# A change to a kernel

A Trainium2 kernel in Tile. Each change is traced through the code before it is run; then its result is given, and at the end why.

## The inputs

From the reference program:

~~~python
D_MODEL = 1024
BATCH = 1
SEQ = 1024
DEPTH = 2
N_MIXERS = 2
HEAD_DIM_A = 64
DIL_GROUPS = ((128, 1), (512, 4), (2048, 16))
HEADS_PER_GROUP_A = 6
N_HEADS_A = HEADS_PER_GROUP_A * len(DIL_GROUPS)
WIDTH_A = N_HEADS_A * HEAD_DIM_A
N_BUCKETS = 32
T5_MAX_DISTANCE = 1024
N_HEADS_B = 16
QK_NOPE_DIM = 64
QK_ROPE_DIM = 32
V_HEAD_DIM = 64
Q_LORA_RANK = 256
KV_LORA_RANK = 128
WIDTH_B = N_HEADS_B * V_HEAD_DIM
IN_B = Q_LORA_RANK + KV_LORA_RANK + QK_ROPE_DIM + WIDTH_B
ROPE_THETA = 10000.0
Q_BLOCK = 128
DEPTH_A = (DEPTH + N_MIXERS - 1) // N_MIXERS
DEPTH_B = DEPTH // N_MIXERS
DEEPNORM_ALPHA = (2.0 * DEPTH) ** 0.25
DEEPNORM_BETA = (8.0 * DEPTH) ** -0.25
LN_EPS = 1e-5
RMS_EPS = 1e-6
NEG_INF = -1e30
DA_HEADS = 4
DA_QK_DIM = 64
DA_V_DIM = 2 * DA_QK_DIM
DA_ROT_DIM = DA_QK_DIM // 4
ROPE_THETA_2 = 500000.0
RET_HEADS = 4
RET_QK_DIM = 32
RET_V_DIM = 2 * RET_QK_DIM
RET_THETA = 10000.0
RET_CHUNK = 128
POOL_GROUPS = 4
POOL_DIM = 64
IN_WIDTH = 2560
D_FF = 2816
def setup_inputs(seed=0):
    out = dict(first_inputs(seed))
    for name, value in second_inputs(seed + 1).items():
        if name != "x":
            out[name + "_2"] = value
    return out
def setup_inputs(seed=0):
    import zlib
    import numpy as np
    out = dict(_drawn_inputs(seed))
    spreads = {}
    factors = {'rel_bias': 8.0, 'ada_b': 8.0, 'b_q_norm': 8.0, 'b_w_uq': 7.866, 'b_kv_norm': 8.0}
    for name, (base, spread) in spreads.items():
        noise = np.random.default_rng([zlib.crc32(name.encode()), seed]).standard_normal(out[name].shape)
        drawn = base * np.exp(spread * noise) if base else spread * noise
        out[name] = __import__('jax').numpy.asarray(drawn.astype(out[name].dtype))
    for name, factor in factors.items():
        out[name] = (out[name] * factor).astype(out[name].dtype)
    return out
~~~

## The kernel

This version passes the check below. Parts that the changes do not touch are left out, as marked.

~~~python
import itertools
import math
from contextlib import ExitStack, contextmanager
import numpy as np
import concourse.bass as bass
import concourse.bacc as bacc
import concourse.tile as tile
from concourse import bass_utils, mybir
from concourse.masks import make_identity
F32 = mybir.dt.float32
F32R = mybir.dt.float32r
I32 = mybir.dt.int32
# ... lines 13 to 17 left out
P = 128
S = 1024
D = 1024
NT = 8
# ... lines 22 to 26 left out
HB = 16
# ... lines 28 to 30 left out
def host_constants():
# ... lines 32 to 50 left out
    pos = np.arange(S, dtype=f)
# ... lines 52 to 86 left out
class UT:
    def __init__(self, k, name):
        self.hi = [k.ut.tile([P, 4, KT, P], F32R, tag=f"uh{h}", name=f"uh{h}_{name}") for h in range(2)]
        self.lo = [k.ut.tile([P, 4, KT, P], F32R, tag=f"ul{h}", name=f"ul{h}_{name}") for h in range(2)]
# ... lines 91 to 94 left out
class Pools:
    def __init__(self, rest, tags):
        self.rest, self.tags = rest, tags
    def tile(self, shape, dtype, **kw):
        return self.tags.get(kw.get("tag"), self.rest).tile(shape, dtype, **kw)
class TagPool:
    def __init__(self, k, ctx, name, bufs, side):
        self.k, self.ctx, self.name, self.bufs, self.side, self.pools = k, ctx, name, bufs, side, {}
    def reserve(self, *tags):
        for t in tags:
            self.pools[t] = self.k.pool(self.ctx, f"{self.name}_{t}", bufs=self.bufs, side=self.side)
    def tile(self, shape, dtype, **kw):
        t = kw.get("tag") or kw["name"]
        if t not in self.pools:
            self.reserve(t)
        return self.pools[t].tile(shape, dtype, **kw)
PASSES = ((1, 0), (0, 0), (0, 1))
class Kern:
    def __init__(self, nc, tc, ins, out):
# ... lines 114 to 117 left out
        self.ps = Pools(None, {})
# ... lines 119 to 122 left out
    def tr(self, *args):
        ins = self.nc.tensor.transpose(*args)
        if self.pin:
            self.tc.keep_in_program_order(ins)
    def nm(self, s):
        self.n += 1
        return f"{s}_{self.n}"
    def pool(self, ctx, name, bufs=1, space=None, side="left"):
        kw = {} if space is None else {"space": space}
        if space != DRAM:
            kw["side"] = side
        return ctx.enter_context(self.tc.tile_pool(name=self.nm(name), bufs=bufs, **kw))
    def tags(self, ctx, name, bufs=1, side="left"):
        return TagPool(self, ctx, name, bufs, side)
    def psum(self, ctx, left="", right=""):
        for side, tags in (("left", left), ("right", right)):
            for t in tags:
                self.ps.tags[t] = self.pool(ctx, "ps" + t, space=PSUM, side=side)
    def pp(self, tag, bufs, shape=None):
        return self.ps.tile(shape or [P, 512], F32, tag=tag, bufs=bufs, name=self.nm(tag))
    def raw(self, shape=None):
        return self.wr.tile(shape or [P, 1024], F32, tag="wr", bufs=5, name=self.nm("wr"))
# ... lines 145 to 152 left out
    def wsplit(self, hi, lo, raw, eng=None, cut=1, act=False):
        (self.nc.scalar.copy if act else self.nc.vector.tensor_copy)(hi, raw)
        n = hi.shape[-1] // cut
        for c in range(cut):
            cs = slice(c * n, (c + 1) * n)
            (eng or self.nc.gpsimd).tensor_tensor(lo[..., cs], raw[..., cs], hi[..., cs].bitcast(F32), OP.subtract)
    def bcast_load(self, dst, row):
        self.nc.sync.dma_start(dst, row.partition_broadcast(P))
    def load_w(self, pool, w, c0, n, kts=KT, tag="w", bufs=None, dve=0, cut=1):
# ... lines 162 to 165 left out
        for k0 in range(0, kts, step):
            m = min(step, kts - k0)
            r = self.raw([P, step, n])
# ... lines 169 to 186 left out
    def gemm_T_half(self, w, ut, half, ps, cols=slice(0, P), kts=range(KT)):
# ... lines 188 to 191 left out
    def gemm_N(self, ps, w, cols, lhs, kts=KT):
# ... lines 193 to 198 left out
    def transposes(self, dst, src, n):
        for k in range(n):
            self.tr(dst[:, k], src[:, k * P:(k + 1) * P], self.ident)
# ... lines 202 to 207 left out
    def rsqrt(self, y, v, pool, src=None, mul=1.0, eps=0.0):
# ... lines 209 to 214 left out
        if v.shape[-1] == 1 and len(v.shape) == 2:
# ... lines 216 to 218 left out
            for _ in range(3):
# ... lines 220 to 223 left out
        for _ in range(3):
# ... lines 225 to 230 left out
    def rms_rstd(self, src, n, eps, junk, pool):
        nc = self.nc
        srcs = src if isinstance(src, list) else [src]
        sums = [pool.tile([P, 1], F32, tag="ss", bufs=4, name=self.nm("ss")) for _ in srcs]
# ... lines 235 to 243 left out
    def setup(self, ctx):
# ... lines 245 to 248 left out
        self.dr = self.pool(ctx, "dram", space=DRAM)
        self.ident = self.cp.tile([P, P], F32, name="ident")
        make_identity(nc, self.ident)
        self.xs = [self.dr.tile([S, D], F32, name=f"xs{j}") for j in range(2)]
        self.modd = self.dr.tile([4, 1024], F32, name="modd")
    def transposed_columns(self, dst, rows_ap, nrow, pool):
# ... lines 255 to 257 left out
        ps = self.pp("t", 2)
        self.tr(ps[:, :nrow], t, self.ident[:nrow, :nrow])
        nc.vector.tensor_copy(dst, ps[:, :nrow])
    def phase_A(self, x_in):
        nc, i = self.nc, self.i
        with ExitStack() as ctx:
# ... lines 264 to 266 left out
            tvd = self.dr.tile([18, 512], F32, name="tvd")
            tbd = self.dr.tile([18, P, 512], F32, name="tbd")
            self.psum(ctx, "tg")
            with ExitStack() as c0:
                tp = self.tags(c0, "a0", side="right")
# ... lines 272 to 296 left out
                for g in range(3):
                    ps = self.pp("x", 3)
                    self.mm(ps[:6, :], rb[:, g * 6:(g + 1) * 6], oh[:, g, :], start=True, stop=True)
                    tvs.append(tp.tile([6, 512], F32, tag="tv", bufs=3, name=self.nm("tv")))
# ... lines 301 to 312 left out
                for kt in range(KT):
                    for j in range(2):
                        r = self.raw()
# ... lines 316 to 319 left out
                        else:
                            nc.vector.scalar_tensor_tensor(acc[:, j], r, cs[:, kt:kt + 1], acc[:, j], OP.mult, OP.add)
                for c0 in (0, WA, 2 * WA):
                    self.ready[c0] = self.load_w(self.wp, i["a_w_in"][0], c0, P, dve=1 - c0)
                mp = self.pp("m", 1, [16, P])
                for c in range(16):
                    self.mm(mp, cz[:, c * 16:c * 16 + 16], acc[:, c // 8, c % 8 * P:(c % 8 + 1) * P],
                            start=(c == 0), stop=(c == 15))
                row = tp.tile([16, P], F32, name="row")
                nc.vector.tensor_copy(row, mp)
                mt = self.pp("t", 2)
                self.tr(mt[:, :16], row, self.ident[:16, :16])
                nc.vector.tensor_tensor(mc, mc, mt[:, :16], OP.add)
                for t in range(4, NT):
                    self.tc.keep_in_program_order(load_x(t))
                for h in range(2):
                    if h:
                        for t in range(4, NT):
                            turn_x(t)
                    for kt in range(KT):
                        xm = tp.tile([P, 512], F32, tag="xm", bufs=4, name=self.nm("xm"))
                        nc.vector.tensor_scalar(xm, xT[h][:, kt], mc[:, 8 + kt:9 + kt], mc[:, kt:kt + 1], OP.mult, OP.add)
                        nc.scalar.activation(ut.hi[h][:, :, kt], xT[h][:, kt], AF.Identity,
                                             bias=mc[:, kt:kt + 1], scale=mc[:, 8 + kt:9 + kt])
                        eng = nc.gpsimd if kt % 3 == 2 else nc.vector
                        eng.tensor_tensor(ut.lo[h][:, :, kt], xm.rearrange("p (t n) -> p t n", n=P),
                                          ut.hi[h][:, :, kt].bitcast(F32), OP.subtract)
                for g in range(3):
                    nc.sync.dma_start(tvd[g * 6:(g + 1) * 6, :], tvs[g])
                    nc.sync.dma_start(tbd[g * 6:(g + 1) * 6],
                                      tvd[g * 6:(g + 1) * 6, None, :].to_broadcast([6, P, 512]))
            c1 = ExitStack()
            self.psum(c1, "", "so")
            ag = self.tags(ctx, "ag")
# ... lines 354 to 360 stand in the diff
            groups = [(hp, g) for hp in range(3) for g in range(3)]
            qkv, os = {}, {}
            fills = [self.dil_project(lp, ut, w_in, *grp, qkv) for grp in groups]
            sgs = {}
            gates = {grp: self.dil_gate(lp, ut, w_in, *grp, sgs) for grp in groups}
            gate_w = lambda hp, g: 3 * WA + g * 384 + hp * P
            self.w_in, self.order = w_in, []
            for hp, g in groups:
                if hp and g == 0:
                    self.order += [gate_w(hp - 1, gg) for gg in range(3)]
                self.order += [j * WA + g * 384 + hp * P for j in range(3)]
            self.order += [gate_w(2, g) for g in range(3)]
            for n, _ in enumerate(fills[0]):
                self.pin = n >= 5
            mods = self.mod_jobs(lp, cs, ((0, 2), (1, 0), (1, 1), (1, 2)))
            more, pend = [], []
            def fill(n):
                while n and more:
                    if next(more[0], self) is self:
                        more.pop(0)
                    else:
                        n -= 1
            def step(job, n):
                if job:
                    job.scores()
                if pend:
                    pend[0].transpose()
                fill(n)
                if pend:
                    pend.pop().values()
                if job:
                    pend.append(job)
            for j, (hp, g) in enumerate(groups):
# ... lines 394 to 402 stand in the diff
                done = 0
                for m, job in enumerate(jobs):
# ... lines 405 to 425 stand in the diff
        w = self.next_w(c0)
        self.next_w(c0, 1)
        ps = [self.pp("g", 2) for _ in range(2)]
        sg = sgs[hp, g] = lp.tile([P, S], F32, tag="sg", bufs=2, name=self.nm("sg"))
        for h in range(2):
            for k0 in (0, 4):
                self.gemm_T_half(w, ut, h, ps[h], kts=range(k0, k0 + 4))
                if k0:
                    th = lp.tile([P, 512], F32, tag="xs", bufs=3, name=self.nm("th"))
                    self.silu2(sg[:, h * 512:(h + 1) * 512], ps[h], th)
                yield
# ... lines 437 to 445 stand in the diff
        nc.sync.dma_start(yT[c0:c0 + P, :], sg)
        yield
    def mod_jobs(self, lp, cs, jobs):
        nc, i = self.nc, self.i
        accs, rows = {}, {}
        def load(slot, layer, part, kt):
            rows[slot, kt] = r = self.raw()
            nc.sync.dma_start(r, i["ada_w"][layer, kt * P:(kt + 1) * P, part * 1024:(part + 1) * 1024])
        def weigh(slot, kt):
            r = rows.pop((slot, kt))
            if kt == 0:
                accs[slot] = r
            acc = accs[slot]
            if kt == 0:
                w = nc.vector.tensor_scalar(acc, r, cs[:, 0:1], None, OP.mult)
            else:
                w = nc.vector.scalar_tensor_tensor(acc, r, cs[:, kt:kt + 1], acc, OP.mult, OP.add)
            self.tc.keep_in_program_order(w)
        def reduce(slot, layer, part):
            ab = self.raw([1, 1024])
            nc.sync.dma_start(ab, i["ada_b"][layer, None, part * 1024:(part + 1) * 1024])
            for q in range(2):
                qs = slice(q * 512, (q + 1) * 512)
                ps = self.pp("t", 2)
                self.mm(ps[:1], self.ones, accs[slot][:, qs], start=True, stop=True)
                if part == 1:
                    nc.vector.scalar_tensor_tensor(ab[:, qs], ps[:1], 1.0, ab[:, qs], OP.add, OP.add)
                else:
                    nc.vector.tensor_tensor(ab[:, qs], ps[:1], ab[:, qs], OP.add)
            nc.sync.dma_start(self.modd[slot, None, :], ab)
        def taps(l):
            rows[l] = self.raw([2 * NCT, 4, P])
            nc.sync.dma_start(rows[l][:, 0:3], i["conv_w_2"][l].rearrange("j (c p) -> c j p", p=P))
            nc.sync.dma_start(rows[l][:, 3], i["conv_b_2"][l].rearrange("(c p) -> c p", p=P))
        def turn(l):
            ps = self.pp("t", 2, [P, 4, P])
            for j in range(4):
                self.tr(ps[:, j, :2 * NCT], rows[l][:, j], self.ident[:2 * NCT, :2 * NCT])
            nc.vector.tensor_copy(self.cw[l], ps[:, :, :2 * NCT])
        self.cw = [self.cp.tile([P, 4, 2 * NCT], F32, name=f"cw{l}") for l in range(2)]
        for slot, job in enumerate(jobs):
            for kt in range(KT + 1):
# ... lines 488 to 491 left out
                yield
            for _ in range(3):
                yield
            reduce(slot, *job)
            yield
        for l in range(2):
            taps(l)
            yield
        for _ in range(3):
            yield
        for l in range(2):
            turn(l)
            yield
    def dil_project(self, lp, ut, w_in, hp, g, res):
        nc = self.nc
        dil = DILS[g]
        c0 = g * 384 + hp * P
# ... lines 509 to 512 left out
        hl = S // dil // 2
        halves = [slice(0, hl), slice(hl, 2 * hl)]
        out = res[hp * 3 + g] = []
        def project(c, h, evac, tag):
            w = self.next_w(c)
            self.next_w(c, 1)
            ps = self.pp(tag, 2)
            for k0 in (0, 4):
                self.gemm_T_half(w, ut, h, ps, kts=range(k0, k0 + 4))
                if k0:
                    evac(h, perm(ps))
                yield
        def tiles(*names):
            return [lp.tile([P, S], F32R, tag=n, bufs=2, name=self.nm(n)) for n in names]
        def split_q(q):
            def evac(h, ps):
                for r, o, t in zip(rows, rows[::-1], q):
                    nc.scalar.copy(flat(t[r])[:, :, halves[h]], ps[r])
                for r, o, t in zip(rows, rows[::-1], q):
                    nc.vector.tensor_tensor(flat(t[o])[:, :, halves[h]], ps[r],
                                            flat(t[r])[:, :, halves[h]].bitcast(F32), OP.subtract)
            return evac
        def split_k(k, low):
            def evac(h, ps):
                for r, t in zip(rows, k):
                    nc.scalar.copy(flat(t[r])[:, :, halves[h]], ps[r])
                for r, o, t, u in zip(rows, rows[::-1], k, low):
                    for d in (r, o):
                        nc.vector.tensor_tensor(flat(u[d])[:, :, halves[h]], ps[r],
                                                flat(t[r])[:, :, halves[h]].bitcast(F32), OP.subtract)
                for r, o, t in zip(rows, rows[::-1], k):
                    nc.scalar.copy(flat(t[o])[:, :, halves[h]], ps[r])
            return evac
        rows = [slice(a * 64, a * 64 + 64) for a in range(2)]
# ... lines 547 to 553 stand in the diff
        for j, h in order if first else sorted(order):
            yield from project(j * WA + c0, h, evacs[j], "t" if first and (j, h) == (2, 0) else "g")
        vh = lp.tile([P, NT, P], F32R, tag="vh", bufs=2, name=self.nm("vh"))
        vl = lp.tile([P, NT, P], F32R, tag="vl", bufs=2, name=self.nm("vl"))
        out.append((vh, vl))
        for h in range(2):
            tp = self.pp("t", 2, [P, 4, P])
            self.transposes(tp, vt[:, h * 512:(h + 1) * 512], 4)
            self.split(vh[:, h * 4:h * 4 + 4], vl[:, h * 4:h * 4 + 4], tp)
        yield
    def dil_batches(self, lp, hp, g, tbd, std, qkv, os):
        nc = self.nc
        dil = DILS[g]
        kern = self
        def perm(ap):
            return ap.rearrange("p (i d) -> p d i", d=dil)
        def flat(ap):
            return ap.rearrange("p (d i) -> p d i", d=dil)
        o = os[hp, g] = lp.tile([P, S], F32, tag="o", bufs=3, name=self.nm("o"))
        class Head:
            def __init__(self, a):
                self.a, self.r0 = a, a * 64
                T = lp.tile([P, 384], F32, tag="T", bufs=2, name=kern.nm("T"))
                src = tbd[g * 6 + hp * 2 + a]
                nc.sync.dma_start(T, bass.AP(src.tensor, src.offset + 127, [[511, P], [1, 384]]))
                if g == 2:
                    nc.vector.memset(T[0:64, 192:256], NEG)
                    nc.vector.memset(T[64:128, 128:192], NEG)
                bat = []
                if g == 0:
                    bat.append((64, 128, [(0, 0, 64), (960, 896, 0)], [T[0:64, 128:256], T[0:64, 64:192]]))
                    for j0 in (1, 3, 5, 7):
                        js = [j for j in (j0, j0 + 1) if j < 8]
                        bat.append((128, 256, [(128 * j - 64, 128 * j - 128, 128 * j) for j in js], [T[:, 64:320]]))
                elif g == 1:
                    for qt in range(2):
                        bs = T[:, 128:384] if qt == 0 else T[:, 0:256]
                        for ph in (0, 2):
                            bat.append((128, 256, [(p * 256 + qt * P, p * 256, p * 256 + qt * P)
                                                   for p in (ph, ph + 1)], [bs]))
                else:
                    for j0 in (0, 4):
                        bat.append((128, 128, [(j * P, j * P, j * P) for j in range(j0, j0 + 4)], [T[:, 128:256]]))
                self.stats = lp.tile([P, 9, 2], F32, tag="stats", bufs=2, name=kern.nm("stats"))
# ... lines 598 to 601 left out
                for n, b in enumerate(bat):
                    self.jobs.append(Job(self, col, n == len(bat) - 1, *b))
                    col += len(b[2])
            def finish(self):
# ... lines 606 to 613 left out
                dst = std[hp][:, c:c + 2]
# ... lines 615 to 625 left out
                        nc.sync.dma_start(v[e], st[e * 64:(e + 1) * 64, 0:8])
        class Job:
            def __init__(self, head, col, last, rows, wd, tl, bias):
                self.head, self.col, self.last, self.rows, self.wd, self.tl, self.bias = head, col, last, rows, wd, tl, bias
                self.nblk = wd // P
            def scores(self):
                rows, wd, tl, bias, col, hd = self.rows, self.wd, self.tl, self.bias, self.col, self.head
                q, k = qkv[:2]
                nb = len(tl)
                sp = kern.pp("s", 2, [P, 512 // wd, wd])
                for j, (q0, k0, _) in enumerate(tl):
                    qa = q[hd.a][:, q0:q0 + rows]
                    for n in range(2):
                        kern.mm(sp[:rows, j, :], qa, k[n][hd.a][:, k0:k0 + wd], start=(n == 0), stop=(n == 1))
                xs = self.xs = lp.tile([P, 512 // wd, wd], F32, tag="xs", bufs=3, name=kern.nm("xs"))
                if len(bias) == 1:
                    nc.vector.scalar_tensor_tensor(xs[:rows, :nb], sp[:rows, :nb], 0.125,
                                                   bias[0][:, None, :].to_broadcast([rows, nb, wd]),
                                                   OP.mult, OP.add)
                else:
                    for j in range(nb):
                        nc.vector.scalar_tensor_tensor(xs[:rows, j], sp[:rows, j], 0.125, bias[j],
                                                       OP.mult, OP.add)
                nc.vector.tensor_reduce(hd.nmx[:rows, col:col + nb], xs[:rows, :nb], AX.X, OP.max, negate=True)
                for j in range(nb):
                    nc.scalar.activation(xs[:rows, j], xs[:rows, j], AF.Exp, bias=hd.nmx[:rows, col + j:col + j + 1],
                                         accum_out=hd.sm[:rows, col + j:col + j + 1])
            def transpose(self):
                rows, nb, nblk = self.rows, len(self.tl), self.nblk
                tp = kern.pp("t", 2, [P, 4, P])
                for j in range(nb):
# ... lines 657 to 664 stand in the diff
                hd, rows, nblk = self.head, self.rows, self.nblk
                vh, vl = qkv[2]
                if hd.ops is None:
                    hd.ops = kern.pp("o", 1, [P, 1024])
                vs = slice(hd.r0, hd.r0 + 64)
                for j, (q0, k0, op) in enumerate(self.tl):
                    n = 0
                    for b in range(nblk):
                        kb = k0 // P + b
                        for x, y in ((vl, self.ph), (vh, self.ph), (vh, self.pl)):
                            kern.mm(hd.ops[:64, op:op + rows], x[:, kb, vs], y[:, j * nblk + b, :rows],
                                    start=(n == 0), stop=(n == 3 * nblk - 1))
                            n += 1
                if self.last:
                    hd.finish()
# ... lines 680 to 690 stand in the diff
        nc.scalar.activation(e, e, AF.Exp)
        for g in range(3):
            nc.vector.tensor_tensor(z[:, :, :, g], e[:, :, :, g], st[:, :, :, g, 1], OP.mult)
        nc.vector.tensor_reduce(zz, z, AX.X, OP.add)
# ... lines 695 to 703 stand in the diff
        eng.tensor_tensor(t[1], b, sin, OP.mult)
        eng.tensor_tensor(t[3], a, sin, OP.mult)
        eng.tensor_tensor(t[2], b, cos, OP.mult)
        eng.tensor_tensor(a, t[0], t[1], OP.subtract)
        eng.tensor_tensor(b, t[2], t[3], OP.add)
    def phase_B(self, ut):
        nc, i = self.nc, self.i
        w_in = i["b_w_in"][0]
        sgd = self.dr.tile([1024, S], F32, name="sgd")
        yT = self.dr.tile([1024, S], F32, name="yTb")
        rd = self.dr.tile([HB, S], F32, name="rdb")
        with ExitStack() as ctx:
            kp = self.tags(ctx, "bk")
            cr = ExitStack()
            rp = self.tags(cr, "bl", side="right")
            lat = [rp.tile([P, 3, S], F32R, name=self.nm("lat")) for _ in range(2)]
            kbuf = [[kp.tile([96, S], F32R, name=self.nm("kb")) for _ in range(2)] for _ in range(4)]
            rope = kp.tile([P, NT, 2, 16], F32, name="rope32")
            nc.sync.dma_start(rope, i["k_rope32"])
            with ExitStack() as c1:
                gp = self.tags(c1, "b1g", bufs=2)
                c0 = ExitStack()
                lp = self.tags(c0, "b1", side="right")
                self.psum(c1, "tnm", "g")
                gq = lp.tile([P, 384], F32, name="gq")
                self.bcast_load(gq[:, :256], i["b_q_norm"][0])
                self.bcast_load(gq[:, 256:], i["b_kv_norm"][0])
                w = self.load_w(lp, w_in, 0, 416, tag="wb", bufs=4, dve=1)
                cs = {}
                def latent(t):
# ... lines 734 to 749 left out
                def turn(t):
                    c = cs.pop(t)
                    tp = self.pp("t", 2, [P, 4, P])
                    self.transposes(tp, c, 3)
                    self.tr(tp[:32, 3, :], c[:, 384:416], self.ident)
                    ts = slice(t * P, (t + 1) * P)
                    self.split(lat[0][:, :, ts], lat[1][:, :, ts], tp[:, :3])
                    self.split(kbuf[0][0][64:96, ts], kbuf[0][1][64:96, ts], tp[:32, 3])
                for t in range(NT + 2):
                    if t < NT:
                        latent(t)
                    if t > 1:
                        self.pin = t < NT
                        turn(t - 2)
                self.pin = False
                c0.close()
                for j in range(8):
                    ps = [self.pp("g", 3) for _ in range(2)]
                    self.gemm_T(self.load_w(gp, w_in, 416 + j * P, P), ut, ps)
                    sg = gp.tile([P, S], F32, tag="sg", bufs=1, name=self.nm("sg"))
                    for h in range(2):
                        th = gp.tile([P, 512], F32, tag="th", bufs=2, name=self.nm("th"))
                        self.silu2(sg[:, h * 512:(h + 1) * 512], ps[h], th)
                    nc.sync.dma_start(sgd[j * P:(j + 1) * P, :], sg)
# ... lines 774 to 776 left out
            yb = yT.rearrange("(k p) n -> k p n", p=P)
# ... lines 778 to 782 left out
            with ExitStack() as c2:
                tail = self.mla_heads(c2, cr, lat, kbuf, rope, sgd, yT, rd, begin_tail)
        return self.tail_finish(ct, tail, parts[1:], i["b_w_out"][0], self.xs[0], 1)
    def mla_heads(self, ctx, cr, lat, kbuf, rope, sgd, yT, rd, begin_tail):
        nc, i = self.nc, self.i
        lp = self.tags(ctx, "b2")
        qp_ = self.tags(cr, "b2q", side="right")
# ... lines 790 to 793 left out
        def quad_w(qd):
            wq = self.load_w(qp_, w_uq, qd * 384, 384, 2, tag="wq", dve=qd == 0)
            qr = qp_.tile([P, NT, 4, 96], F32, tag="qr", bufs=1, name=self.nm("qr"))
            r = self.raw([P, 4, 2, 64])
# ... lines 798 to 801 left out
            vt = self.ut.tile([P, NT, 4, P], F32R, tag=("uh1", "ul1")[qd % 2], name=self.nm("v"))
            quad[qd] = (qr, wv, vt, wq)
        def quad_q(qd, t, ps):
            qr, _, _, wq = quad[qd]
# ... lines 806 to 810 left out
        def quad_v(qd, t, ps):
            _, wv, vt, _ = quad[qd]
# ... lines 813 to 815 left out
            self.split(vt[:, t, :, 0:64], vt[:, t, :, 64:128], ps)
        def pair_k(qd, pr, half, ps=None):
# ... lines 818 to 825 left out
        def pair_o(j):
            sg = lp.tile([P, S], F32, tag="sgb", bufs=1, name=self.nm("sg"))
            nc.sync.dma_start(sg, sgd[j * P:(j + 1) * P, :])
            pair[j] = (sg, lp.tile([P, S], F32, tag="ob", bufs=2, name=self.nm("o")))
        def head_qT(head, h, ps=None):
# ... lines 831 to 834 left out
            for t in range(4):
                self.tr(ps[:96, t, :], quad[head // 4][0][:, h * 4 + t, head % 4, :], self.ident)
            self.split(qh[:, h * 4:h * 4 + 4], ql[:, h * 4:h * 4 + 4], ps[:96], scale)
        stats, probs, outs, vps = {}, {}, {}, {}
        def scores(n):
# ... lines 840 to 851 left out
            pe = lp.tile([P, S], F32, tag="pe", bufs=2, name=self.nm("pe"))
# ... lines 853 to 865 left out
        def values(qp, part):
            head = qp // 4
            hq, a = head % 4, head % 2
            pt, vt, o = outs[qp], quad[head // 4][2], pair[head // 2][1]
# ... lines 870 to 872 left out
            for k in range(part * 4, part * 4 + 4):
                if k == 0:
                    self.mm(ps, vt[:, k, hq, :], pt[:, 0, k, :], start=True, stop=False)
                self.mm(ps[:64], vt[:, k, hq, 0:64], pt[:, 1, k, :], start=False, stop=False)
                if k:
                    self.mm(ps, vt[:, k, hq, :], pt[:, 0, k, :], start=False, stop=(k == KT - 1))
# ... lines 879 to 884 left out
        def finish(head):
# ... lines 886 to 889 left out
            if head % 2:
                j = head // 2
                sg, o = pair.pop(j)
                rb = self.raw()
                for b in range(2):
                    nc.sync.dma_start(rb[b * 64:(b + 1) * 64, :], rd[j * 2 + b].partition_broadcast(64))
                nc.gpsimd.tensor_tensor(sg, sg, rb, OP.mult)
                nc.gpsimd.tensor_tensor(o, o, sg, OP.mult)
                nc.sync.dma_start(yT[j * P:(j + 1) * P, :], o)
# ... lines 899 to 908 left out
        for n in range(NQ + 4):
# ... lines 910 to 916 left out
            more = head + 2 < HB and qd * 4 + 4 < HB
            if more and s == 0:
                quad_w(qd + 1)
            if more and 1 <= s < 9:
# ... lines 921 to 931 left out
            if more and 0 <= s < 8:
                quad_q(qd + 1, s, self.pp("g", 1))
            if more and s in (9, 11):
                pair_k(qd + 1, 0, s // 11)
            if more and s in (10, 12):
# ... lines 937 to 941 left out
    def tail_weights(self, pool, w_out, kts, gate, eng, pin=False):
        nc = self.nc
        w = {}
        for n, kt in enumerate(kts):
            r = self.raw()
# ... lines 947 to 950 left out
            w[kt] = [pool.tile([P, D], F32R, tag="wo", bufs=2 * len(kts), name=self.nm("wo")) for _ in range(2)]
            self.wsplit(w[kt][0], w[kt][1], r, nc.vector if n % 2 and eng is nc.vector else None, act=(pin and n % 2 == 0))
        return w
    def tail_begin(self, ctx, parts, w_out, layer, eng):
        pool = self.tags(ctx, "fe", side="right")
        if layer == 0:
            self.psum(ctx, "", "y")
        gate = self.raw()
        self.bcast_load(gate, self.modd[0] if layer == 0 else self.modd[3])
        w = self.tail_weights(pool, w_out, [k for ks, _ in parts for k in ks], gate, eng, layer == 0)
        return pool, gate, w, parts
    def tail_finish(self, ctx, early, late, w_out, x_res, layer):
        nc, i = self.nc, self.i
        ut = UT(self, f"n{layer}")
        xd = self.xs[layer]
        ep, gate, w, first = early
        with ctx:
            lp = self.tags(ctx, "ft")
            self.psum(ctx, "t", "y" if layer else "")
            w.update(self.tail_weights(lp, w_out, [k for ks, _ in late for k in ks], gate, nc.vector))
# ... lines 971 to 986 left out
            def product(t, side):
                pool, parts = sides[side]
                m = sum(len(ks) for ks, _ in parts)
                if side == 0:
                    ps[t] = self.pp("y", 2, [P, 1024])
                yr = pool.tile([P, m, P], F32, tag="yr", bufs=1, name=self.nm("yr"))
                yh = pool.tile([P, m, P], F32R, tag="yh", bufs=2 - side, name=self.nm("yh"))
                yl = pool.tile([P, m, P], F32R, tag="yl", bufs=2 - side, name=self.nm("yl"))
                c = 0
                for j, (ks, rows) in enumerate(parts):
                    m = slice(c, c + len(ks))
                    nc.sync.dma_start(yr[:, m], rows[:, :, t * P:(t + 1) * P].rearrange("k p n -> p k n"))
                    nc.scalar.copy(yh[:, m], yr[:, m])
                    eng = nc.gpsimd if side == 0 and layer else nc.vector
                    eng.tensor_tensor(yl[:, m], yr[:, m], yh[:, m].bitcast(F32), OP.subtract)
                    for kt in ks:
                        for n, (a, b) in enumerate(PASSES):
                            for h in range(2):
                                hs = slice(h * 512, (h + 1) * 512)
                                self.mm(ps[t][:, hs], (yh, yl)[b][:, c], w[kt][a][:, hs],
                                        start=(side == 0 and n == 0 and c == 0),
                                        stop=(side == 1 and n == 2 and j == len(parts) - 1 and kt == ks[-1]))
                        c += 1
            def norm(t):
                xt = self.raw()
# ... lines 1012 to 1056 left out
    def phase_mix(self, l, ut, x_res):
        nc, i = self.nc, self.i
        w_in = i["w_in_2"][l]
        mixd = self.dr.tile([S, 1024], F32, name=f"mixd{l}")
        with ExitStack() as ctx:
# ... lines 1062 to 1066 left out
            c1 = ExitStack()
            self.psum(c1, "", "xsv")
            rest = self.retention(self.tags(c1, "rt"), dp, wn, l, ut, w_in, mixd)
            def late_pool():
                c1.close()
# ... lines 1072 to 1077 left out
            def load_y(early, h):
                y0 = early[1][h] = self.raw([P, 2, 512])
# ... lines 1080 to 1086 left out
            def products(early, t):
                w, _, yy, ps = early
                ps.append(self.pp("y", 2, [P, 1024]))
# ... lines 1090 to 1101 left out
    def pool_mixer(self, lp, us, pooled, sums, l, mixd):
# ... lines 1103 to 1112 left out
        for ti in range(2):
# ... lines 1114 to 1116 left out
            for j, w_ in enumerate((1, 2) if ti == 0 else (1, 2, 4, 8)):
                r0 = 64 if w_ == (2, 8)[ti] else 0
                nx = sums[:, ti, j % 2]
                nc.vector.tensor_tensor(nx[r0:, w_:], cur[r0:, w_:], cur[r0:, :S - w_], OP.add)
                nc.vector.tensor_copy(nx[r0:, :w_], cur[r0:, :w_])
                lev.append(nx)
# ... lines 1123 to 1138 left out
    def retention(self, lp, dp, wn, l, ut, w_in, mixd):
        nc, i = self.nc, self.i
        us, pooled = dp.tile([P, 2, 2, S], F32, tag="dv0", name=self.nm("pu")).rearrange("p a b n -> a p b n")
        sums = dp.tile([P, 2, 2, S], F32, tag="dv1", name=self.nm("pc"))
# ... lines 1143 to 1145 left out
        sg = lp.tile([P, NT, 256], F32, name="rsg")
        cx = ExitStack()
        w_pool = [self.load_w(pool, w_in, 2304 + ti * P, P, dve=1)
                  for ti, pool in enumerate((wn, self.tags(cx, "wx", side="right")))]
# ... lines 1150 to 1182 left out
        for t in range(NT):
            th = lp.tile([P, 256], F32, tag="rth", bufs=2, name=self.nm("rth"))
            self.silu2(sg[:, t], proj(w, t), th)
# ... lines 1186 to 1194 left out
        km = [lp.tile([P, 4, P], F32, name=self.nm("rkm")) for _ in range(2)]
# ... lines 1196 to 1199 left out
        for t in range(NT):
# ... lines 1201 to 1203 left out
            self.tr(tp[:, 0], qk[:, t, 0:128], self.ident)
            self.tr(tp[:, 1], xq[:, 0:128], self.ident)
            self.tr(tp[:, 2], qk[:, t, 128:], self.ident)
# ... lines 1207 to 1242 left out
        def finish(t):
# ... lines 1244 to 1248 left out
            nc.gpsimd.tensor_tensor(v[:, t], v[:, t], sg[:, t], OP.mult)
            nc.sync.dma_start(mixd[t * P:(t + 1) * P, 512:768], v[:, t])
        return finish
    def diff_attention(self, dp, wn, l, ut, w_in, mixd, rest, late_pool, begin_tail, end, products):
# ... lines 1253 to 1257 left out
        cf, lv = self.raw([P, 3, P])[:, 0], self.raw([P, 2, 2, 64])
# ... lines 1259 to 1261 left out
        nc.vector.tensor_copy(cm[:, 1], self.ident)
# ... lines 1263 to 1273 left out
        for pr in range(2):
# ... lines 1275 to 1284 left out
            vs.append(v)
        lp = late_pool()
        wq, raw_qk, qs, ks, ex, pt, oas = {}, {}, {}, {}, {}, {}, {}
        def load_qk(h):
            wq[h] = []
            for k0 in (0, 4):
                r = self.raw([P, 4, 256])
# ... lines 1292 to 1310 left out
        def turn(n):
            h, t = divmod(n, NT)
            c = raw_qk.pop(n)
            if t % 4 == 0:
                ks[h, t // 4] = [lp.tile([P, 2, 512], F32R, tag=x, bufs=3, name=self.nm(x)) for x in ("dk", "dkl")]
            kk, kl = ks[h, t // 4]
            q = qs[n] = lp.tile([P, 2, P], F32R, tag="dq", bufs=4, name=self.nm("dq"))
            tp = self.pp("t", 2, [P, 4, P])
            self.transposes(tp, c.rearrange("p a b -> p (a b)"), 3)
            ts = slice(t % 4 * P, (t % 4 + 1) * P)
            nc.scalar.copy(kk[:, :, ts], tp[:, 1:3])
            rows = [slice(m * 64, (m + 1) * 64) for m in range(2)]
            for m, r in enumerate(rows):
                nc.scalar.copy(q[r, m], tp[r, 0])
            nc.vector.tensor_tensor(kl[:, :, ts], tp[:, 1:3], kk[:, :, ts].bitcast(F32), OP.subtract)
            for m, r in enumerate(rows):
                nc.vector.tensor_tensor(q[rows[1 - m], m], tp[r, 0], q[r, m].bitcast(F32), OP.subtract)
        def scores(n, m):
            h, t = divmod(n, NT)
            W = (t + 1) * P
# ... lines 1331 to 1336 left out
            for c0 in range(0, W, 512):
                c1 = min(W, c0 + 512)
                cs = slice(c0, c1)
                kk, kl = ks[h, c0 // 512]
                self.mm(sp[:, cs], q[:, m], kk[:, m, :c1 - c0], start=True, stop=False)
                self.mm(sp[:, cs], q[:, m], kl[:, m, :c1 - c0], start=False, stop=(c1 < W))
# ... lines 1343 to 1345 left out
            es.append(lp.tile([P, S], F32, tag=f"de{m}", bufs=3 - 2 * m, name=self.nm("de")))
# ... lines 1347 to 1395 left out
        for n in range(-LEAD, NQ + LAG + 1):
# ... lines 1397 to 1417 left out
            if 0 <= u - 1 < NQ:
                turn(u - 1)
# ... lines 1420 to 1440 left out
    def out_product(self, ps, y, w, kts, start=False, stop=False):
        m = 3 * len(kts) - 1
        for n, (kt, (a, b)) in enumerate(itertools.product(kts, PASSES)):
# ... lines 1444 to 1446 left out
    def mix_tail(self, ctx, early, l, mixd, x_res):
        nc, i = self.nc, self.i
        ut = UT(self, f"m{l}")
        w_early, _, yy, ps = early
        xd = self.dr.tile([S, D], F32, name=f"xm{l}")
        with ctx:
# ... lines 1453 to 1455 left out
            def weights(kt):
                w[kt] = hi, lo = [lp.tile([P, D], F32R, tag=f"wo{kt}{a}", name=self.nm("wo")) for a in range(2)]
                raw = self.raw() if kt in (1, 3) else lp.tile([P, D], F32, tag="wm", bufs=2, name=self.nm("wm"))
                nc.sync.dma_start(raw, i["w_out_2"][l, kt * P:(kt + 1) * P])
                self.wsplit(hi, lo, raw, nc.vector if kt in (1, 3) else None)
# ... lines 1461 to 1477 left out
            for t in range(NT):
# ... lines 1479 to 1481 left out
                else:
                    ps.append(self.pp("y", 2, [P, 1024]))
# ... lines 1484 to 1497 left out
                xt = self.raw()
# ... lines 1499 to 1502 left out
                us.append(self.pre_norm(xt, gb[:, 1], lp))
# ... lines 1504 to 1510 left out
        ps = self.pp("y", 2, [P, 1024])
        self.gemm_T_half(w, ut, 0, ps[:, :512])
        self.ready[c] = w, ps
    def phase_mlp(self, l, ut, x_res, last):
# ... lines 1515 to 1517 left out
        xd = None if last else self.dr.tile([S, D], F32, name=f"xf{l}")
        with ExitStack() as ctx:
            dw = self.tags(ctx, "dw", bufs=2, side="right")
# ... lines 1521 to 1524 left out
            slots = itertools.cycle((("y", 2), ("y", 2), ("g", 1)))
# ... lines 1526 to 1529 left out
            cuts = lambda t: halves if last and t == NT - 1 else (slice(0, D),)
            def load(t):
                if t < NT:
                    xts[t] = self.raw()
# ... lines 1534 to 1537 left out
            def residual(t):
# ... lines 1539 to 1541 left out
                for c in cuts(t):
                    self.tc.keep_in_program_order(
                        nc.vector.scalar_tensor_tensor(xt[:, c], y[:, t, c], rs[t], xt[:, c], OP.mult, OP.add))
                    dst = self.out if last else xd
# ... lines 1546 to 1552 left out
            def up(c, act):
# ... lines 1554 to 1561 left out
                t = lp.tile([P, S], F32, tag="z", bufs=4, name=self.nm("cv"))
                nc.scalar.activation(t, ps, AF.Identity, bias=cw[:, 3, c:c + 1], scale=cw[:, 2, c:c + 1])
                nc.vector.scalar_tensor_tensor(t[:, 1:], ps[:, :S - 1], cw[:, 1, c:c + 1], t[:, 1:],
                                               OP.mult, OP.add)
                nc.vector.scalar_tensor_tensor(t[:, 2:], ps[:, :S - 2], cw[:, 0, c:c + 1], t[:, 2:],
# ... lines 1567 to 1570 left out
            def gated(gate, val):
                nc.vector.tensor_tensor(gate, gate, val, OP.mult)
                hh = lp.tile([P, S], F32R, tag="hh", bufs=4, name=self.nm("hh"))
                hl = lp.tile([P, S], F32R, tag="hl", bufs=4, name=self.nm("hl"))
# ... lines 1575 to 1577 left out
            def down_psum(split=False):
                a, b = ([self.pp(*next(slots), [P, 1024]) for _ in range(2)] if split else
# ... lines 1580 to 1588 left out
            def weights(g0, n):
                return [self.load_w(dw if j < 2 else self.pw, w_dn[(g0 + j) * P:(g0 + j + 1) * P], 0, D, 1)[0]
# ... lines 1591 to 1604 left out
            for ct in range(NCT):
# ... lines 1606 to 1609 left out
                hs.append(gated(gate, up(NCT + ct, False)))
# ... lines 1611 to 1615 left out
            if not last:
# ... lines 1617 to 1621 left out
            ps = [down_psum() for _ in range(PRE)] + [None] * (NT - PRE)
            for t in range(PRE):
                down_tile(ps[t][0], hs, ws, t, 0, LAST - 1)
            for t in range(NT + LAGT):
                if t < NT:
                    self.pin = True
                    if t >= PRE:
                        ps[t] = down_psum(last and t == NT - 1)
                    half, full = ps[t]
                    down_tile(half, hs, ws, t, LAST - 1 if t < PRE else 0)
                    for c, p in zip(cuts(t), half if len(cuts(t)) > 1 else [full]):
                        nc.vector.tensor_tensor(y[:, t, c], y[:, t, c], p, OP.add)
                    if t:
                        residual(t - 1)
                    rstd(t)
                    if t == NT - 1:
                        residual(t)
                if not last and 1 < t <= NT + 1:
                    norm(t - 2)
                self.pin = False
                if not last and t >= LAGT:
                    self.to_T(y[:, t - LAGT], nut, t - LAGT)
                load(t + 5)
        return None if last else (nut, xd)
def build(nc, tc, ins, out):
    with ExitStack() as ctx:
        k = Kern(nc, tc, ins, out)
        k.setup(ctx)
        ut, xd = k.phase_A(ins["x"][0])
        ut, xd = k.phase_B(ut)
        k.pw = k.tags(ctx, "pw", bufs=3, side="right")
        for l in range(2):
            ut, xd = k.phase_mix(l, ut, xd)
            r = k.phase_mlp(l, ut, xd, l == 1)
            if r:
                ut, xd = r
def launch_arrays(inputs):
    a = {n: np.ascontiguousarray(np.asarray(v)) for n, v in inputs.items()}
    a.update(host_constants())
# ... lines 1661 to 1667 stand in the diff
        build(nc, tc, aps, out[0])
    res = bass_utils.run_bass_kernel_spmd(nc, [arrays], core_ids=[0])
    return np.asarray(res.results[0]["out"]).reshape(1, S, D)
~~~

## The check

Each version is built for the chip and then run in the instruction-level simulator with its race detector on. The run must end, and the outputs must be finite and agree with the reference within bounds. A version can fail by a data race, a semaphore race, a deadlock, NaN or inf, wrong values, a read of memory that it has not written, or a refusal by the build. The simulator fills memory that was never written with NaN and refuses most reads of bytes that still belong to an earlier tile. Tile gives a tile its slot at its first write; tiles of one tag take their slots in the order in which the code first writes them, while other ready work may be reordered; a deadlock over slots is found when the kernel is built.

## Change 1, to the kernel above

~~~diff
--- before.py
+++ after.py
@@ -354,7 +354,7 @@
             lp = Pools(self.tags(c1, "al", side="right"), {t: ag for t in ("sg", "wb", "xs", "o")})
             yT = self.dr.tile([WA, S], F32, name="yTa")
             std = self.dr.tile([3, S, 12], F32, name="std")
-            wtd = self.dr.tile([3, 3, 2, S], F32, name="wtd")
+            wtd = self.dr.tile([3, 3, 2, NT, P], F32, name="wtd")
             parts = [([3 * g + hp for g in range(3)], yT.rearrange("(g h p) n -> h g p n", g=3, p=P)[hp])
                      for hp in range(3)]
             w_in = i["a_w_in"][0]
@@ -394,9 +394,12 @@
                 jobs = self.dil_batches(lp, hp, g, tbd, std, qkv[j], os)
                 pieces = 12
                 if hp and g == 0:
+                    turn_w = []
                     for gg in range(3):
                         more += [gates[hp - 1, gg], self.dil_product(lp, hp - 1, gg, sgs, os, wtd, yT)]
                         pieces += 5
+                    more.insert(1, itertools.chain.from_iterable(turn_w))
+                    pieces += 1
                 more += [fills[j + 1]] if j < 8 else [gates[2, 0]]
                 if j == 8:
                     pieces = 4
@@ -405,21 +408,21 @@
                     n = pieces * (m + 1) // len(jobs) - done
                     step(job, n)
                     if m == 0 and hp and g == 0:
-                        self.dil_weights(lp, hp - 1, std, wtd)
+                        turn_w.append(self.dil_weights(lp, hp - 1, std, wtd))
                     done += n
                     next(mods, None)
                 if j < 8:
                     fill(100)
             step(None, 0)
-            self.dil_weights(lp, 2, std, wtd)
+            turn_w = self.dil_weights(lp, 2, std, wtd)
             self.next_w(3 * WA + 2 * 384 + 2 * P)
             self.pin = False
             c1.close()
             ct = ExitStack()
             tail = self.tail_begin(ct, parts[:2], i["a_w_out"][0], 0, nc.vector)
-            for g in range(3):
-                for _ in itertools.chain(gates[2, g], self.dil_product(lp, 2, g, sgs, os, wtd, yT)):
-                    pass
+            last = [self.dil_product(lp, 2, g, sgs, os, wtd, yT) for g in range(3)]
+            for _ in itertools.chain(gates[2, 0], gates[2, 1], turn_w, *last[:2], gates[2, 2], last[2]):
+                pass
         return self.tail_finish(ct, tail, parts[2:], i["a_w_out"][0], x_in, 0)
     def dil_gate(self, lp, ut, w_in, hp, g, sgs):
         c0 = 3 * WA + g * 384 + hp * P
@@ -437,9 +440,9 @@
     def dil_product(self, lp, hp, g, sgs, os, wtd, yT):
         nc = self.nc
         sg = sgs[hp, g]
-        wb = self.raw()
+        wb = lp.tile([P, S], F32, tag="wb", bufs=1, name=self.nm("wb"))
         for a in range(2):
-            nc.sync.dma_start(wb[a * 64:(a + 1) * 64, :], wtd[hp, g, a, :].partition_broadcast(64))
+            nc.sync.dma_start(wb[a * 64:(a + 1) * 64, :], wtd[hp, g, a].rearrange("t p -> (t p)").partition_broadcast(64))
         nc.vector.tensor_tensor(sg, sg, wb, OP.mult)
         (nc.vector if hp == 2 else nc.gpsimd).tensor_tensor(sg, sg, os[hp, g], OP.mult)
         c0 = g * 384 + hp * P
@@ -547,7 +550,7 @@
         q, k, low = tiles("q0", "q1"), tiles("k0", "k1"), tiles("kl0", "kl1")
         out += [q, (k, low)]
         evacs = [split_q(q), split_k(k, low)]
-        vt = self.raw()
+        vt = lp.tile([P, S], F32, tag="vt", bufs=1, name=self.nm("vt"))
         evacs.append(lambda h, ps: nc.scalar.copy(flat(vt)[:, :, halves[h]], ps))
         first = hp + g == 0
         order = [(j, h) for h in range(2) for j in range(3)]
@@ -657,8 +660,8 @@
                     for b in range(nblk):
                         kern.tr(tp[:, j * nblk + b, :rows], self.xs[:rows, j, b * P:(b + 1) * P],
                                 kern.ident[:rows, :rows])
-                self.ph = lp.tile([P, 4, P], F32R, tag="pth", bufs=1, name=kern.nm("pth"))
-                self.pl = lp.tile([P, 4, P], F32R, tag="ptl", bufs=1, name=kern.nm("ptl"))
+                self.ph = lp.tile([P, 4, P], F32R, tag="pth", bufs=2, name=kern.nm("pth"))
+                self.pl = lp.tile([P, 4, P], F32R, tag="ptl", bufs=2, name=kern.nm("ptl"))
                 m = nb * nblk
                 kern.split(self.ph[:, :m, :rows], self.pl[:, :m, :rows], tp[:, :m, :rows])
             def values(self):
@@ -680,11 +683,12 @@
         return [job for a in range(2) for job in Head(a).jobs]
     def dil_weights(self, lp, hp, std, wtd):
         nc = self.nc
-        wb = self.raw()
+        wb = lp.tile([P, 224], F32, tag="dw", bufs=1, name=self.nm("dw"))
         st = wb[:, 0:96].rearrange("p (t a g s) -> p t a g s", t=NT, a=2, g=3)
         nc.sync.dma_start(st, std[hp].rearrange("(t p) (a g s) -> p t a g s", p=P, a=2, g=3))
         mn, zz = (wb[:, c:c + 16].rearrange("p (t a) -> p t a", a=2) for c in (96, 112))
-        e, z = (wb[:, c:c + 48].rearrange("p (t a g) -> p t a g", a=2, g=3) for c in (128, 176))
+        e = wb[:, 128:176].rearrange("p (t a g) -> p t a g", a=2, g=3)
+        z = wb[:, 176:224].rearrange("p (g a t) -> p t a g", a=2, g=3)
         nc.vector.tensor_reduce(mn, st[:, :, :, :, 0], AX.X, OP.min)
         for g in range(3):
             nc.vector.tensor_tensor(e[:, :, :, g], mn, st[:, :, :, g, 0], OP.subtract)
@@ -695,9 +699,14 @@
         nc.vector.reciprocal(zz, zz)
         for g in range(3):
             nc.vector.tensor_tensor(z[:, :, :, g], e[:, :, :, g], zz, OP.mult)
-        for g in range(3):
-            for a in range(2):
-                nc.sync.dma_start(wtd[hp, g, a, :].rearrange("(t p) -> p t", p=P), z[:, :, a, g])
+        def turn():
+            ps = self.pp("t", 2)
+            self.tr(ps[:48, :P], wb[:, 176:224], self.ident)
+            rows = lp.tile([48, P], F32, tag="dz", bufs=1, name=self.nm("dz"))
+            nc.vector.tensor_copy(rows, ps[:48, :P])
+            nc.sync.dma_start(wtd[hp].rearrange("g a t p -> (g a t) p"), rows)
+            yield
+        return turn()
     def rope_pairs(self, eng, a, b, cos, sin, pool, shp):
         t = [pool.tile(shp, F32, tag=f"rp{j}", bufs=2, name=self.nm("rp")) for j in range(4)]
         eng.tensor_tensor(t[0], a, cos, OP.mult)
@@ -1661,7 +1670,7 @@
     return a
 def kernel(**inputs):
     arrays = launch_arrays(inputs)
-    nc = bacc.Bacc("TRN2", target_bir_lowering=False, num_devices=1)
+    nc = bacc.Bacc("TRN2", target_bir_lowering=False, num_devices=1, dynamic_dma_scratch_size=1024)
     aps = {n: nc.dram_tensor(n, list(a.shape), F32, kind="ExternalInput").ap() for n, a in arrays.items()}
     out = nc.dram_tensor("out", [1, S, D], F32, kind="ExternalOutput").ap()
     with tile.TileContext(nc) as tc:
~~~

### Trace

1. The hunks in order.
 - `wtd` is reshaped to `[3, 3, 2, NT, P]` in DRAM, with the same bytes.
 - In the group loop, a list `turn_w` goes into `more` at index 1 through `chain.from_iterable`, and `pieces` grows by 1.
 - `dil_weights` now returns a generator. It is appended after job 0 for hp 1 and 2, and kept in `turn_w` for the last hp. The closing loop over gates and products is reordered.
 - `dil_product`: `wb` moves from `raw` to tag `wb`, bufs 1, and its DMA reads `(t p)`.
 - `dil_project`: `vt` moves to tag `vt`, bufs 1.
 - `pth` and `ptl` go from 1 to 2 buffers.
 - `dil_weights`: its tile moves to tag `dw`, bufs 1, and `z` is laid out as (g a t). A `turn` adds one PE transpose in PSUM tag `t`, a tile `dz` of `[48, P]`, a vector copy and one DMA.
 - `dynamic_dma_scratch_size=1024` is passed to the builder.

2. Indices of `wtd`. `z` covers columns 176 to 223, and column 176 + 16g + 8a + t holds element (t, a, g). The transpose of `wb[:, 176:224]` gives `[48, 128]`, where row 16g + 8a + t carries the positions p. The DMA writes these rows to `wtd[hp]` flattened as `(g a t) p`, in the same order. The reader takes `wtd[hp, g, a]` as `(t p)`, which is position t*128 + p. First row: g=0, a=0, t=0. Middle row 21: g=1, a=0, t=5. Last row 47: g=2, a=1, t=7. All agree.

3. Operands of `turn`. The transpose input is 128 partitions by 48 columns of fp32 with the 128x128 identity. Its output `ps[:48, :P]` is 512 bytes per partition in one bank. The vector copy goes from PSUM to SBUF, and the DMA starts from SBUF. The Trainium skill's PSUM page says that DMA cannot reach PSUM, and this path respects that. The reduction of `z` over g has a step of 16 elements along the free dimension, as later dimensions may have.

4. Does the list iterator find the generator in time? For hp=1, g=0 there are 2 heads of 5 jobs, 10 jobs in all, and `pieces` = 12 + 15 + 1 = 28. `fill(100)` ended the previous group, so `more` starts empty and becomes gate 0, turn, product 0, gate 1, and so on.
 - At m=0, n = 28//10 = 2, so two of the gate's four yields are taken. Then `turn_w.append(...)` runs.
 - At m=1, n = 56//10 - 2 = 3. Two gate yields are taken, the gate is popped, and the chain gives the turn.
 - The iterator was not touched while the list was empty, so it is not exhausted early. `turn` precedes `dil_product` 0, and all three products of that hp come after the DMA into `wtd`.
 - Steps total 12 + 15 + 1, matching `pieces`.

5. Is `std` complete when `dil_weights` is traced? Step m=0 calls `pend.pop().values()` on the last job of the previous group, which calls `hd.finish()`. The `std` read follows it in the code, as before.

6. Single buffers inside the loop. `vt` is written by the evacuations of one projection and read by its transposes before that generator's last yield. The next projection writes later, so one slot turns over. `wb` is consumed by the first multiply of its product before the next product writes it. `dw` is read by `turn` at m=1, and the next `dil_weights` comes three groups later. The two-slot `pth` and `ptl` only relax a wait. None of these forms a cycle.

7. Order at the end. `sg` has two slots. The chain traces gates 2,0 and 2,1, then the turn, then both products, then gate 2,2 and its product. The third `sg` is first written after product 0 has read the first, so no cycle arises there. `next_w` is still called in the order 2,0, 2,1, 2,2.

8. Which pools are open when the last turn runs? The pool line is `lp = Pools(self.tags(c1, "al", side="right"), {t: ag for t in ("sg", "wb", "xs", "o")})`. Only those four tags are served by `ag`, which hangs on `ctx`. `dw`, `dz`, `vt` and `pth` fall to `rest`, whose pools are entered on `c1`. After `turn_w = self.dil_weights(lp, 2, std, wtd)` come `c1.close()`, `tail_begin`, and only then the chain with `turn_w`. A generator's body does not run until it is iterated, so all of `turn` for hp=2 is traced after `c1.close()`.

9. Its lines are then followed. `self.pp("t", 2)` is in a `ctx` pool and is open. `self.tr(ps[:48, :P], wb[:, 176:224], ...)` reads a `dw` tile whose pool has been exited. `lp.tile([48, P], ..., tag="dz")` finds `"dz"` already in `self.pools`, since hp 0 and 1 made it, so `reserve` is not called again and the request goes to the exited pool. Meanwhile `tail_begin` opened `fe` on the same right side and wrote weight tiles there. The released space can therefore be given to a new pool before the read of `dw` is traced.

10. Do the other users after the close share this? `dil_gate` uses `sg` and `xs`, and `dil_product` uses `wb` and `o`, all four mapped to `ag`. The old code took the weights tile from `raw`, and its DMAs to `wtd` were traced before the close. Only `dw` and `dz` are misplaced, and they are met on every build.

11. Space. New bytes per partition are wb 4096, vt 4096, pth and ptl 2048 each, dw 896 and dz 512, which is 13,696. The scratch falls from the 16 KiB that the skill's SBUF page names to 1024 by the argument's value, freeing 15,360 if so. Base totals are left out. No printed DMA is issued from GpSimd, so the small ring is not exercised by these lines.

12. Weighing. The loop logic, the layout and the slot turns close. The use of `dw` and `dz` after `c1.close()` does not, and it is independent of schedule. It arises while the program is traced, so a refusal by the builder is the forecast. If the builder let it by, the tiles of `fe` could perhaps compete for the same bytes, as a wait cycle.

Verdict before the run: the build refuses it (chance of passing: 15 in 100).

### Result

The version was refused by the build.

~~~text
AssertionError: assertion failed: !self.released
  line 424, in phase_A: for _ in itertools.chain(gates[2, 0], gates[2, 1], turn_w, *last[:2], gates[2, 2], last[2]):
  line 705, in turn: rows = lp.tile([48, P], F32, tag="dz", bufs=1, name=self.nm("dz"))
  line 99, in tile: return self.tags.get(kw.get("tag"), self.rest).tile(shape, dtype, **kw)
  line 110, in tile: return self.pools[t].tile(shape, dtype, **kw)
~~~

## Trying a fix

Steps 8 and 9 found this fault. The assertion `!self.released` is raised at line 705, where `turn` asks for `dz` from line 424, after `c1.close()`. The `dw` tile that `turn` transposes is also read after the close, so both tags are given a pool on `ctx`, which `ag` supplies.

~~~diff
--- before.py
+++ after.py
@@ -352,5 +352,5 @@
             self.psum(c1, "", "so")
             ag = self.tags(ctx, "ag")
-            lp = Pools(self.tags(c1, "al", side="right"), {t: ag for t in ("sg", "wb", "xs", "o")})
+            lp = Pools(self.tags(c1, "al", side="right"), {t: ag for t in ("sg", "wb", "xs", "o", "dw", "dz")})
             yT = self.dr.tile([WA, S], F32, name="yTa")
             std = self.dr.tile([3, S, 12], F32, name="std")
~~~

Both tiles of `turn` now come from pools that outlive `c1`, so neither the request nor the read meets released space. The late order of gates and products stays. The move carries 896 + 512 bytes per partition from the right side to the left and keeps them beside `fe`, which replaces larger tiles of `c1`. Left-out totals, the scratch of 1024 and a slot cycle near the single `wb` remain as risks, judged modest. Chance of passing: 82 in 100.

The patched version passed the check.

The run confirms that the fault is gone and that the 1,408 bytes per partition on the left side and the single `wb` pass the check; it does not show how much space is left, and the patched version was not run on a chip. For the check the patch cures the fault. It gives up no part of the change, only the early release of `dw` and `dz` at `c1.close()`. Iterating `turn_w` before `c1.close()` would be another way to mend it, untried.

## Why change 1 failed

A pool takes no request once it is released, and a generator's body asks for its tiles when it is iterated, not when it is made. The rule comes from the message; the lifetimes come from the code. In the kernel before change 1 `dil_weights` took `self.raw()` and issued its DMAs before `c1.close()`, so none of its lines met a closed pool.

On a chip. The build refuses this version, so no program exists and nothing reaches a chip.

The trace in hindsight. The forecast was right, by the real cause. Steps 8 and 9 decided it, and the result settles step 12's doubt whether the builder lets this by; it does not. Some statements in the trace are false as written, and none of them bears on the verdict. Step 4 says that the steps total 12 + 15 + 1 and match `pieces`, but `dil_project` yields 13 times, twice for each of its six `project` calls and once at its end, so the total is 29 against 28 and `fill(100)` takes the one left over. Step 7 says that the chain traces gate 2,0, but at j == 8 `pieces = 4` over four jobs already takes its four yields in the group loop, and the chain only finds it ended. Step 7's order of the `next_w` calls holds for those inside the gates alone: `self.next_w(3 * WA + 2 * 384 + 2 * P)`, for gate 2,2, is called before the chain reaches gate 2,1. Step 11 rested on left-out totals, and its 15,360 on reading the scratch argument as bytes per partition; the patched version passes with the same scratch argument. Step 9's `dw` read after the close is a second misplacement, removed in the patched version because `dw` is also served by `ag`; what that read alone would have given was not run.

To carry over. When straight-line code becomes a generator, find where it is iterated and check that every pool it takes tiles from, and every tile it captured, is still open there; here `c1.close()` stood between the call and the iteration.
